# A change to a kernel

A Trainium2 kernel in raw Bass. Each change is traced through the code before it is run; then its result is given, and at the end why.

## The inputs

From the reference program:

~~~python
D_MODEL = 1024
BATCH = 1
SEQ = 256
DEPTH = 1
CHUNK = 64
N_META = 16
Q_BLOCK = 128
N_PAD = Q_BLOCK - N_META
PREFIX = N_PAD + N_META
MIX_WIDTH = D_MODEL
RET_HEADS = 4
RET_DV = (MIX_WIDTH // 2) // RET_HEADS
RET_DK = RET_DV // 2
FOX_HEADS = 8
FOX_DH = (MIX_WIDTH // 2) // FOX_HEADS
D_FF = 2816
CONV_W = 3
ROPE_BASE = 10000.0
EPS = 1e-6
NEG = -1e30
RET_QK = RET_HEADS * RET_DK
RET_V = RET_HEADS * RET_DV
FOX_W = FOX_HEADS * FOX_DH
SPLIT_POINTS = (RET_QK, 2 * RET_QK, 2 * RET_QK + RET_V, 2 * RET_QK + 2 * RET_V,
                2 * RET_QK + 2 * RET_V + FOX_W, 2 * RET_QK + 2 * RET_V + 2 * FOX_W,
                2 * RET_QK + 2 * RET_V + 3 * FOX_W)
IN_WIDTH = 2 * RET_QK + 2 * RET_V + 3 * FOX_W + FOX_HEADS
DEPTH_2 = 2
SB_HEADS = 8
SB_HEAD_DIM = 64
SB_WIDTH = SB_HEADS * SB_HEAD_DIM
CONV_CH = D_MODEL // 2
CONV_K = 31
NORM_EPS = 1e-6
LN_EPS = 1e-5
IN_SIZES = [SB_WIDTH, SB_WIDTH, SB_WIDTH, CONV_CH, CONV_CH, D_MODEL, D_MODEL]
def setup_inputs(seed=0):
    out = dict(first_inputs(seed))
    for name, value in second_inputs(seed + 1).items():
        if name != "x":
            out[name + "_2"] = value
    return out
def setup_inputs(seed=0):
    import zlib
    import numpy as np
    out = dict(_drawn_inputs(seed))
    spreads = {}
    factors = {'ret_norm_g': 5.411,
     'ffn_norm_g': 3.419,
     'conv_b': 5.02,
     'conv_b_2': 3.576,
     'conv_ln_b_2': 6.626}
    for name, (base, spread) in spreads.items():
        noise = np.random.default_rng([zlib.crc32(name.encode()), seed]).standard_normal(out[name].shape)
        drawn = base * np.exp(spread * noise) if base else spread * noise
        out[name] = __import__('jax').numpy.asarray(drawn.astype(out[name].dtype))
    for name, factor in factors.items():
        out[name] = (out[name] * factor).astype(out[name].dtype)
    return out
~~~

## The kernel

This version passes the check below. Parts that the changes do not touch are left out, as marked.

~~~python
from contextlib import ExitStack
import numpy as np
import concourse.bass as bass
from concourse import mybir
F32 = mybir.dt.float32
F32R = mybir.dt.float32r
ALU = mybir.AluOpType
ACT = mybir.ActivationFunctionType
P = 128
D = 1024
DC = D // P
SEQ, META = 256, 16
T = META + SEQ
# ... lines 14 to 17 left out
FOX_H, FOX_DH = 8, 64
SB_H, SB_DH = 8, 64
CONV_W, CONV_K = 3, 31
CC = 4
T_A, T_B = META - CONV_W + 1, META
PAD = 112
EPS, LN_EPS, NEG = 1e-6, 1e-5, -1e30
S8 = DC * P
HALF = FC // 2
S11 = HALF * P
BLK = [(0, 128), (128, 256), (256, 272)]
SB_AT = [0, 272, 416]
# ... lines 30 to 33 left out
RET_FROM = [0, 80, 208]
# ... lines 35 to 40 left out
N_UP, N_DN, N_WO, N_QKV1, N_MIX, N_AC = 11, 4, 2, 6, 9, 2
# ... lines 42 to 57 left out
for name, n in [("later", T), ("mask", FOXW), ("dist", RETW), ("cos", T), ("sin", T), ("prob", 2 * FOXW),
                ("probT", SBW), ("decay", 2 * RETW), ("csum", T), ("wff", DC * FOX_H), ("wffg", DC * FOX_H),
                ("fbias", 1), ("lf", 3 * FOX_H), ("mx", 8), ("nmx", 8), ("rsum", 8), ("rinv", 8)]:
# ... lines 61 to 81 left out
def tap_plan():
    plan, done, last, n = [], [0] * CC, [None] * CC, 0
    for s in range(4 * N_MIX):
        room = 0 if s < 2 else 4 if s < G_GLU else 6 if s % 2 == 0 or s <= SB_FROM else 4
        plan.append([])
        while room and min(done) < CONV_K:
            ready = [c for c in range(CC) if done[c] < CONV_K and s >= 2 * c + 2]
            c = min(ready, key=lambda c: (done[c], c))
            if not ready or (len(ready) == 1 and done[c] == CONV_K):
                break
            plan[-1].append((c, done[c], n, last[c]))
            last[c], done[c], n, room = n, done[c] + 1, n + 1, room - 1
    assert n == CC * CONV_K
    return plan
# ... lines 96 to 101 stand in the diff
def build(nc, hT, meta2, w8, w11, wff, fbias, prm_d, cst1_d, cst_d, outT):
    ctx = ExitStack()
    with ctx:
        def sb(name, shape, dt=F32):
            return ctx.enter_context(nc.sbuf_tensor(name, shape, dt))
        def sem(name):
            return ctx.enter_context(nc.semaphore(name))
        raw = sb("raw", [P, 4, S11])
        whi = sb("whi", [P, 4, S11], F32R)
        wlo = sb("wlo", [P, 4, S11], F32R)
        h = sb("h", [P, DC, T])
        xh = sb("xh", [P, DC, T], F32R)
        xl = sb("xl", [P, DC, T], F32R)
# ... lines 115 to 117 left out
        vT = sb("vT", [P, 3, 512])
# ... lines 119 to 121 left out
        m2 = sb("m2", [P, DC, META])
        acc = sb("acc", [P, T])
# ... lines 124 to 139 left out
        wff_s, wffg = (s1(x).rearrange("p (k n) -> p k n", k=DC) for x in ("wff", "wffg"))
        ff_s, fe_s, csum, fb_s = (s1(x)[0:FOX_H, :] for x in ("ff", "fe", "csum", "fbias"))
# ... lines 142 to 151 left out
        W = [ctx.enter_context(nc.psum_tensor(f"W{i}", [P, 512], F32)) for i in range(4)]
        X = [ctx.enter_context(nc.psum_tensor(f"X{i}", [P, 512], F32)) for i in range(4)]
        raw_landed = [sem(f"raw_landed{j}") for j in range(4)]
        hi_ready = [sem(f"hi_ready{j}") for j in range(4)]
        lo_ready = [sem(f"lo_ready{j}") for j in range(4)]
        mm_done = sem("mm_done")
        evac_done = sem("evac_done")
        xh_ready, xl_ready = sem("xh_ready"), sem("xl_ready")
        sq_ready, acc_done = sem("sq_ready"), sem("acc_done")
        acc_zero = sem("acc_zero")
        stat_mm, var_ready, sqrt_ready, r_ready = (sem(x) for x in ("stat_mm", "var_ready", "sqrt_ready", "r_ready"))
        conv_ready, act_ready = sem("conv_ready"), sem("act_ready")
        up_ready, prod_ready = sem("up_ready"), sem("prod_ready")
        ah_ready, al_ready = sem("ah_ready"), sem("al_ready")
        cv_step = sem("cv_step")
        zero_set = sem("zero_set")
        h_landed = [sem(f"h_landed{i}") for i in range(DC // 2)]
        prm_landed, cst_landed, c1_landed, m2_landed, ff_landed = (
            sem(x) for x in ("prm_landed", "cst_landed", "c1_landed", "m2_landed", "ff_landed"))
        wffg_ready, ff_mm, ff_step, ff_abs, ff_log, lt_mm, lf_ready, c_mm, c_ready = (
            sem(x) for x in ("wffg_ready", "ff_mm", "ff_step", "ff_abs", "ff_log", "lt_mm", "lf_ready", "c_mm", "c_ready"))
        vt_mm, vt_ready = sem("vt_mm"), sem("vt_ready")
        fl_mm, fl_max, fl_exp, fp_step, fp_ready, ft_mm, ft_ready, fo_mm, fo_hi, fo_lo, fl_step = (
            sem(x) for x in ("fl_mm", "fl_max", "fl_exp", "fp_step", "fp_ready", "ft_mm", "ft_ready", "fo_mm",
                             "fo_hi", "fo_lo", "fl_step"))
        rot_step, rot_ready = sem("rot_step"), sem("rot_ready")
        rs_mm, rd_ready, rs_ready, ro_mm, ro_copy, ro_sq, rv_mm, rvar_ready, rsqrt_ready, rn_step, rg_ready, ro_ready, ro_hi, ro_lo = (
            sem(x) for x in ("rs_mm", "rd_ready", "rs_ready", "ro_mm", "ro_copy", "ro_sq", "rv_mm", "rvar_ready",
                             "rsqrt_ready", "rn_step", "rg_ready", "ro_ready", "ro_hi", "ro_lo"))
        trans_done = sem("trans_done")
        glu_sig, u_ready, conv_step = (sem(x) for x in ("glu_sig", "u_ready", "conv_step"))
        v2_mm, v2_ready = sem("v2_mm"), sem("v2_ready")
        z_mm, soft_step, sp_step, keep_ready, cum_mm, arg_ready, attn_ready, o_mm, o_hi, o_lo = (
            sem(x) for x in ("z_mm", "soft_step", "sp_step", "keep_ready", "cum_mm", "arg_ready",
                             "attn_ready", "o_mm", "o_hi", "o_lo"))
        ln_step, ln_sum, ln_mm, ln_cent, ln_sq, ln_var, ln_sqrt, ln_rcp, ln_norm, ln_silu, s_hi, s_lo = (
            sem(x) for x in ("ln_step", "ln_sum", "ln_mm", "ln_cent", "ln_sq", "ln_var", "ln_sqrt", "ln_rcp", "ln_norm",
                             "ln_silu", "s_hi", "s_lo"))
        sig_ready, mix_ready, mix_hi, mix_lo = (
# ... lines 191 to 196 stand in the diff
        K8A, K8S, K11 = (S8, POOL_ALL), (S8, SHARED), (S11, SHARED)
        @block.sync
        def _(sp):
            def load(g, src, j, cols, first=False):
                if not first:
                    sp.wait_ge(hi_ready[j], g)
                    sp.wait_ge(lo_ready[j], g)
                sp.dma_start(raw[:, j, 0:cols], src).then_inc(raw_landed[j], 16)
            def slab8(n):
                return w8[bass.ds(n, 1), :, :].rearrange("a p c -> p (a c)")
            def slab11(n):
# ... lines 208 to 214 left out
            for i in range(DC // 2):
# ... lines 216 to 225 left out
            loads(N_WO, G_WO1, slab8, W8_WO1, S8)
            loads(N_UP, G_UP1, slab8, W8_UP1, S8)
            loads(N_DN, G_DN1, slab11, 0, S11)
            with sp.Fori(0, LAYERS) as l:
# ... lines 230 to 232 left out
                loads(N_MIX, g + L_MIX, slab8, n8 + W8_MIX, S8)
                loads(N_AC, g + L_AC, slab8, n8 + W8_AC, S8)
                loads(N_WO, g + L_WO, slab8, n8 + W8_WO, S8)
# ... lines 236 to 239 left out
            sp.wait_ge(out_ready, DC)
# ... lines 241 to 243 left out
        def _(pool):
            def lo(g, j, cols):
                pool.wait_ge(hi_ready[j], g + 1)
                pool.tensor_tensor(wlo[:, j, 0:cols], raw[:, j, 0:cols], whi[:, j, 0:cols].bitcast(F32),
                                   ALU.subtract).then_inc(lo_ready[j], 1)
# ... lines 249 to 256 left out
            los(N_WO, G_WO1, K8A)
            los(N_UP, G_UP1, K8S)
            los(N_DN, G_DN1, K11)
            with pool.Fori(0, LAYERS) as l:
# ... lines 261 to 263 left out
                los(N_MIX, g + L_MIX, K8A)
                los(N_AC, g + L_AC, K8A)
                los(N_WO, g + L_WO, K8S)
# ... lines 267 to 269 left out
        def _(act):
            def hi(g, j, cols, first=False):
                act.wait_ge(raw_landed[j], 16 * g + 16)
                if not first:
                    act.wait_ge(mm_done, 4 * g + j - 3)
                act.activation(whi[:, j, 0:cols], raw[:, j, 0:cols], ACT.Copy).then_inc(hi_ready[j], 1)
            def hi_ahead(g, j, own, nxt):
                dg, slot, cols, _ = ahead(j, own, nxt)
                hi(g + dg, slot, cols, first=isinstance(g, int) and g + dg == 0)
# ... lines 279 to 283 left out
            def split_x(p, m, t=0):
                act.activation(xh[:, bass.ds(m, 1), t:], h[:, bass.ds(m, 1), t:], ACT.Copy,
                               scale=prm[:, bass.ds(PRM_G + 8 * p + m, 1)]).then_inc(xh_ready, 1)
# ... lines 287 to 296 left out
                                act.wait_ge(conv_ready, c + 1)
                            else:
                                act.wait_ge(evac_done, 4 * (g + i) + j + 1)
                            act.activation(actv[:, b, t:], gate[:, b, 2 + t:T + 2], ACT.Silu).then_inc(act_ready, 1)
                        else:
                            act.wait_ge(prod_ready, FC * f + c + 1)
                            act.activation(ah[:, bass.ds(c, 1), t:], prod[:, b, t:], ACT.Copy).then_inc(ah_ready, 1)
                warm_up(ACT.Silu)
                with act.Fori(0, N_UP - 1) as i:
                    group(i, own, own)
                group(N_UP - 1, own, nxt)
# ... lines 308 to 315 stand in the diff
                        hi_ahead(g + i, j, K11, nxt)
                        if j % 2:
                            residual_tail(p, 2 * i + j // 2, j // 2, 4 * (g + i) + j + 1, t)
                act.preload_act_table_set("sqrt_and_others")
                with act.Fori(0, N_DN - 1) as i:
                    group(i, K11)
                group(N_DN - 1, nxt)
            def out_proj(g, p, own=K8S, t=0, rounded=0):
                act.preload_act_table_set("sqrt_and_others")
                for i in range(N_WO):
                    for j in range(4):
                        if 4 * i + j >= rounded:
                            hi_ahead(g + i, j, own, own if i < N_WO - 1 else K8S)
                        residual_tail(p, 4 * i + j, j % 2, 4 * (g + i) + j + 1, t)
            hi(0, 0, S8, first=True)
            act.wait_ge(prm_landed, 16)
            for m in range(DC):
                act.wait_ge(h_landed[m // 2], 16)
                split_x(0, m)
            for m in range(DC):
# ... lines 336 to 374 left out
            for s in range(4 * N_QKV1):
                if 0 <= s - FOX_FROM - 3 < FOX_H:
# ... lines 377 to 386 left out
                if 0 <= s - FOX_FROM - 1 < FOX_H:
# ... lines 388 to 401 left out
            for hd in range(1, RET_H):
                ret_sqrt(hd)
            act.wait_ge(evac_done, 4 * N_QKV1)
            act.activation(proj[:, RG:RG + 4, :], proj[:, RG:RG + 4, :], ACT.Silu).then_inc(rg_ready, 1)
            for hd in range(RET_H):
                act.wait_ge(ro_ready, hd + 1)
                act.activation(ah[:, hd, :], proj[:, RET_O + hd, :], ACT.Copy).then_inc(ro_hi, 1)
            out_proj(G_WO1, 1, K8A, T_A, rounded=1)
            sqrt_stat(1, T_A)
            ffn_up(G_UP1, 0, K8S, K11, conv=True)
            ffn_down(G_DN1, 2, K8S, T_B)
# ... lines 413 to 420 stand in the diff
                    n = 3 * (SB_H * l + hd)
                    act.wait_ge(z_mm, SB_H * l + hd + 1)
                    if hd:
                        act.wait_ge(keep_ready, SB_H * l + hd)
                    act.activation(soft, X[hd % 2][:, 0:SBW], ACT.Abs).then_inc(soft_step, 1)
                    act.wait_ge(soft_step, n + 1)
                    act.activation(soft, soft, ACT.Exp, scale=-1.0).then_inc(soft_step, 1)
                    act.wait_ge(soft_step, n + 2)
                    act.activation(soft, soft, ACT.Ln, bias=1.0).then_inc(soft_step, 1)
                def weights(hd):
                    act.wait_ge(arg_ready, SB_H * l + hd + 1)
# ... lines 432 to 435 left out
                for s in range(4 * N_MIX):
# ... lines 437 to 447 left out
                    if s == LN_FROM + 6:
                        act.wait_ge(ln_var, l + 1)
                        act.activation(acc[:, :], acc[:, :], ACT.Sqrt).then_inc(ln_sqrt, 1)
# ... lines 451 to 466 left out
                ga = g + N_MIX
                hi_ahead(ga, 0, K8A, K8A)
                act.wait_ge(evac_done, 4 * ga - DC)
                act.activation(proj[:, GSB:GSB + DC, :], proj[:, GSB:GSB + DC, :], ACT.Sigmoid).then_inc(sig_ready, 1)
                hi_ahead(ga, 1, K8A, K8A)
                act.wait_ge(evac_done, 4 * ga)
                act.activation(proj[:, GCV:GCV + DC, :], proj[:, GCV:GCV + DC, :], ACT.Sigmoid).then_inc(sig_ready, 1)
                hi_ahead(ga, 2, K8A, K8A)
                hi_ahead(ga, 3, K8A, K8A)
                for j in range(4):
                    hi_ahead(ga + 1, j, K8A, K8S)
                    for m in (2 * j, 2 * j + 1):
                        act.wait_ge(mix_ready, DC * l + m + 1)
                        act.activation(ah[:, DC + m, :], proj[:, GSB + m, :], ACT.Copy).then_inc(mix_hi, 1)
                out_proj(ga + N_AC, p)
# ... lines 482 to 493 left out
        def _(dve):
            def lo_ahead(g, j, own, nxt):
                dg, slot, cols, pools = ahead(j, own, nxt)
                if slot not in pools:
                    dve.wait_ge(hi_ready[slot], g + dg + 1)
                    dve.tensor_tensor(wlo[:, slot, 0:cols], raw[:, slot, 0:cols], whi[:, slot, 0:cols].bitcast(F32),
                                      ALU.subtract).then_inc(lo_ready[slot], 1)
            def norm_factor(p, t=0):
                dve.wait_ge(stat_mm, p + 1)
                dve.tensor_scalar(rinv[:, t:], X[3][:, t:T], 1.0 / D, EPS, ALU.mult, ALU.add).then_inc(var_ready, 1)
                dve.wait_ge(sqrt_ready, p + 1)
                dve.reciprocal(rinv[:, t:], rinv[:, t:]).then_inc(r_ready, 1)
            def scaled(out, bank, n, t=0):
# ... lines 507 to 513 stand in the diff
            def add_square(p, m, b, t=0, first=False):
                dve.wait_ge(sq_ready, 8 * p + m + 1)
                dve.wait_ge(acc_zero, p + 1)
                if not first:
                    dve.wait_ge(acc_done, 8 * p + m)
                dve.tensor_tensor(acc[:, t:], acc[:, t:], sq[:, b, t:], ALU.add).then_inc(acc_done, 1)
            def residual(p, m, b, bank, n, slabs, coef, t):
                dve.wait_ge(mm_done, n)
# ... lines 522 to 529 stand in the diff
                ta, tb = (T_A, T_B) if conv else (0, 0)
                def group(i, own, nxt):
                    for j in range(4):
                        b, c = j // 2, 2 * i + j // 2
                        n = 4 * (g + i) + j + 1
                        if j == 0:
                            dve.wait_ge(r_ready, p + 1)
                        if j % 2 == 0:
                            scaled(gate[:, b, 2 + ta:T + 2], j, n, ta).then_inc(evac_done, 1)
                        if j % 2 == 0 and conv:
                            dve.wait_ge(evac_done, n)
                            w = [prm[:, bass.ds(PRM_CW1 + CONV_W * c + k, 1)] for k in range(CONV_W)]
                            dve.tensor_scalar(actv[:, b, tb:], gate[:, b, tb:T], w[0], prm[:, bass.ds(PRM_CB1 + c, 1)],
                                              ALU.mult, ALU.add).then_inc(cv_step, 1)
                            dve.wait_ge(cv_step, 2 * c + 1)
                            dve.scalar_tensor_tensor(actv[:, b, tb:], gate[:, b, tb + 1:T + 1], w[1], actv[:, b, tb:],
                                                     ALU.mult, ALU.add).then_inc(cv_step, 1)
                            dve.wait_ge(cv_step, 2 * c + 2)
                            dve.scalar_tensor_tensor(gate[:, b, tb + 2:T + 2], gate[:, b, tb + 2:T + 2], w[2],
                                                     actv[:, b, tb:], ALU.mult, ALU.add).then_inc(conv_ready, 1)
                        if j % 2:
                            scaled(upv[:, tb:], j, n, tb).then_inc(evac_done, 1)
                            dve.wait_ge(evac_done, n)
                            dve.wait_ge(act_ready, FC * f + c + 1)
                            dve.tensor_tensor(prod[:, b, tb:], actv[:, b, tb:], upv[:, tb:], ALU.mult).then_inc(prod_ready, 1)
                        lo_ahead(g + i, j, own, nxt)
                        if j >= 2:
                            cc = 2 * i + j - 2
                            dve.wait_ge(ah_ready, FC * f + cc + 1)
                            dve.tensor_tensor(al[:, bass.ds(cc, 1), tb:], prod[:, j - 2, tb:],
                                              ah[:, bass.ds(cc, 1), tb:].bitcast(F32), ALU.subtract).then_inc(al_ready, 1)
# ... lines 561 to 566 left out
                        lo_ahead(g + i, j, K11, nxt)
                        if j % 2:
                            residual(p, 2 * i + j // 2, j // 2, j - 1, 4 * (g + i) + j + 1, 2, coef, t)
                clear_sum()
                with dve.Fori(0, N_DN - 1) as i:
                    group(i, K11)
                group(N_DN - 1, nxt)
            def out_proj(g, p, own=K8S, t=0):
                clear_sum()
                for i in range(N_WO):
                    for j in range(4):
                        lo_ahead(g + i, j, own, own if i < N_WO - 1 else K8S)
                        residual(p, 4 * i + j, j % 2, j, 4 * (g + i) + j + 1, 1, 1.0, t)
            dve.memset(warm[:, :], 0.0)
            clear_sum()
            dve.memset(s1("mx"), 0.0).then_inc(zero_set, 1)
            dve.memset(s1("rsum"), 1.0).then_inc(zero_set, 1)
            dve.wait_ge(hi_ready[0], 1)
            dve.tensor_tensor(wlo[:, 0, 0:S8], raw[:, 0, 0:S8], whi[:, 0, 0:S8].bitcast(F32),
                              ALU.subtract).then_inc(lo_ready[0], 1)
            dve.wait_ge(prm_landed, 16)
            for m in range(DC):
                dve.wait_ge(h_landed[m // 2], 16)
                take_lo(0, m)
            dve.wait_ge(ff_landed, 32)
            for k in range(DC):
                dve.tensor_scalar(wffg[:, k, :], wff_s[:, k, :], prm[:, PRM_G + k:PRM_G + k + 1], None,
                                  ALU.mult).then_inc(wffg_ready, 1)
            for m in range(DC):
                add_square(0, m, m % 2, first=m == 0)
            def rows(b):
                return BLK[b][1] - BLK[b][0]
            def forget_gates():
                dve.wait_ge(ff_mm, 1)
                dve.tensor_tensor(ff_s, X[2][0:FOX_H, 0:T], rinv[0:FOX_H, :], ALU.mult).then_inc(ff_step, 1)
# ... lines 602 to 608 left out
            def forget_tokens():
                dve.wait_ge(lt_mm, 1)
                for b in range(3):
                    dve.tensor_scalar(lf_s[0:rows(b), FOX_H * b:FOX_H * b + FOX_H], X[2][0:rows(b), FOX_H * b:FOX_H * b + FOX_H],
                                      -1.0 / FOX_DH ** -0.5, None, ALU.mult).then_inc(lf_ready, 1)
            def fox_max(hd):
                dve.wait_ge(fl_mm, hd + 1)
                if hd == 0:
                    dve.wait_ge(zero_set, 2)
# ... lines 618 to 638 left out
            def values_on_tokens(k, b, bank):
                dve.wait_ge(vt_mm, k + 1)
                dve.tensor_copy(vT[0:rows(b), b, :], X[bank][0:rows(b), :]).then_inc(vt_ready, 1)
# ... lines 642 to 671 left out
            for s in range(4 * N_QKV1):
# ... lines 673 to 677 left out
                if s == FOX_FROM:
                    dve.wait_ge(c_mm, 1)
                    dve.tensor_copy(csum, X[2][0:FOX_H, 0:T]).then_inc(c_ready, 1)
                if 0 <= s - FOX_FROM - 2 < FOX_H:
                    fox_probs(s - FOX_FROM - 2)
                if 0 <= s - FOX_FROM - 1 < FOX_H:
# ... lines 684 to 707 left out
                if s == RET_T:
                    dve.wait_ge(fo_mm, FOX_H)
# ... lines 710 to 727 left out
            out_proj(G_WO1, 1, K8A, T_A)
            norm_factor(1, T_A)
            ffn_up(G_UP1, 0, 1, K8S, K11, conv=True)
            ffn_down(G_DN1, 2, K8S, 1.0, T_B)
            dve.wait_ge(m2_landed, 16)
            dve.tensor_copy(h[:, :, 0:META], m2[:, :, :]).then_inc(trans_done, 1)
            norm_factor(2, T_B)
            clear_sum()
            dve.wait_ge(r_ready, 3)
            for m in range(DC + 1):
                if m < DC:
                    dve.scalar_tensor_tensor(h[:, m, META:], h[:, m, META:], prm[:, PRM_G + 16 + m:PRM_G + 17 + m],
                                             rinv[:, META:], ALU.mult, ALU.mult).then_inc(trans_done, 1)
# ... lines 741 to 747 stand in the diff
            def mixer(g, l, p):
                def taps(s):
                    for c, k, own, before in TAPS[s]:
                        w = prm[:, bass.ds(PRM_CW2 + CC * CONV_K * l + CONV_K * c + k, 1)]
                        if k == 0:
                            dve.wait_ge(u_ready, CC * l + c + 1)
                            dve.tensor_scalar(y[:, c, :], u[:, c, 0:T], w, prm[:, bass.ds(PRM_CB2 + CC * l + c, 1)],
                                              ALU.mult, ALU.add).then_inc(conv_step, 1)
                        else:
                            dve.wait_ge(conv_step, CC * CONV_K * l + before + 1)
                            dve.scalar_tensor_tensor(y[:, c, :], u[:, c, k:k + T], w, y[:, c, :], ALU.mult,
# ... lines 759 to 776 left out
                ga = g + N_MIX
                for s in range(4 * N_MIX):
# ... lines 779 to 784 left out
                    if s == LN_FROM:
                        dve.wait_ge(conv_step, CC * CONV_K * (l + 1))
                        dve.tensor_tensor(acc[:, :], y[:, 0, :], y[:, 1, :], ALU.add).then_inc(ln_step, 1)
                        dve.tensor_tensor(sq[:, 0, :], y[:, 2, :], y[:, 3, :], ALU.add).then_inc(ln_step, 1)
                        dve.wait_ge(ln_step, 5 * l + 2)
                        dve.tensor_tensor(acc[:, :], acc[:, :], sq[:, 0, :], ALU.add).then_inc(ln_sum, 1)
# ... lines 791 to 796 left out
                    if s == LN_FROM + 4:
                        dve.wait_ge(ln_sq, CC * (l + 1))
                        dve.tensor_tensor(acc[:, :], u[:, 0, CONV_K - 1:], u[:, 1, CONV_K - 1:], ALU.add).then_inc(ln_step, 1)
                        dve.tensor_tensor(sq[:, 0, :], u[:, 2, CONV_K - 1:], u[:, 3, CONV_K - 1:], ALU.add).then_inc(ln_step, 1)
                        dve.wait_ge(ln_step, 5 * l + 5)
                        dve.tensor_tensor(acc[:, :], acc[:, :], sq[:, 0, :], ALU.add).then_inc(ln_sum, 1)
                    if s == LN_FROM + 6:
                        dve.wait_ge(ln_mm, 2 * l + 2)
                        dve.tensor_scalar(acc[:, :], X[3][:, 0:T], 1.0 / (CC * P), LN_EPS, ALU.mult, ALU.add).then_inc(ln_var, 1)
                    if s == LN_FROM + 7:
                        dve.wait_ge(ln_sqrt, l + 1)
                        dve.reciprocal(sq[:, 0, :], acc[:, :]).then_inc(ln_rcp, 1)
# ... lines 809 to 820 left out
                    elif s < G_QK and s % 2 == 0:
                        dve.wait_ge(mm_done, n)
                        dve.scalar_tensor_tensor(proj[:, QQ + (s - G_V) // 2, :], W[j][:, 0:T], SB_DH ** -0.5, rinv[:, :],
# ... lines 824 to 828 left out
                    if G_V + 1 < s <= G_V + 4:
                        b = s - G_V - 2
                        dve.wait_ge(v2_mm, 3 * l + b + 1)
                        dve.tensor_copy(vT[0:rows(b), b, :], X[1 + b][0:rows(b), :]).then_inc(v2_ready, 1)
# ... lines 833 to 835 left out
                def attn_gate(j):
                    for m in (2 * j, 2 * j + 1):
                        dve.wait_ge(mm_done, 4 * ga + j + 1)
                        dve.wait_ge(sig_ready, 2 * l + 1)
                        ins = dve.tensor_tensor(proj[:, GSB + m, :], W[m % 4][:, 0:T], proj[:, GSB + m, :], ALU.mult)
                    ins.then_inc(evac_done, 1)
# ... lines 842 to 846 left out
                gb = ga + 1
                for j in range(4):
                    lo_ahead(gb, j, K8A, K8S)
                    for m in (2 * j, 2 * j + 1):
                        dve.wait_ge(mm_done, 4 * gb + j + 1)
                        dve.wait_ge(sig_ready, 2 * l + 2)
                        ins = dve.tensor_tensor(proj[:, GCV + m, :], W[m % 4][:, 0:T], proj[:, GCV + m, :], ALU.mult)
                    ins.then_inc(evac_done, 1)
# ... lines 855 to 858 left out
                    for m in (2 * j, 2 * j + 1):
                        dve.wait_ge(mix_hi, DC * l + m + 1)
                        dve.tensor_tensor(al[:, DC + m, :], proj[:, GSB + m, :], ah[:, DC + m, :].bitcast(F32),
                                          ALU.subtract).then_inc(mix_lo, 1)
                out_proj(ga + N_AC, p)
# ... lines 864 to 876 left out
            for m in range(DC):
# ... lines 878 to 880 left out
        def _(pe):
            def emptied(n):
                if not (isinstance(n, int) and n <= 0):
                    pe.wait_ge(evac_done, n)
            def slab(g, j, rhs, out, at=0, start=True, stop=True, each=None):
                pe.wait_ge(lo_ready[j], g + 1)
                for k, (mh, ml) in enumerate(rhs):
                    if each is not None and k >= each[2]:
                        pe.wait_ge(each[0], each[1] + k - each[2] + 1)
                    w = slice((at + k) * P, (at + k + 1) * P)
                    pe.matmul(out, whi[:, j, w], mh, start=start and k == 0, stop=False, skip_group_check=True)
                    pe.matmul(out, whi[:, j, w], ml, start=False, stop=False, skip_group_check=True)
                    ins = pe.matmul(out, wlo[:, j, w], mh, start=False, stop=stop and k == len(rhs) - 1,
                                    skip_group_check=True)
                return ins
            def x_rhs(t=0):
                return [(xh[:, k, t:], xl[:, k, t:]) for k in range(DC)]
            def a_rhs(t=0):
                return [(ah[:, k, t:], al[:, k, t:]) for k in range(FC)]
            X_RHS, A_RHS = x_rhs(), a_rhs()
            def stat(p, t=0):
                pe.wait_ge(acc_done, 8 * p + 8)
                pe.matmul(X[3][:, t:T], ones, acc[:, t:], start=True, stop=True, skip_group_check=True).then_inc(stat_mm, 1)
# ... lines 904 to 915 stand in the diff
                        project(g + i, j, x_rhs(t), t=t)
            def ffn_down(g, f, t=0):
                def group(i, first=False):
                    for j in range(4):
                        half = j % 2
                        if half == 0:
                            emptied(4 * (g + i) + j - 3)
                        slab(g + i, j, a_rhs(t)[half * HALF:(half + 1) * HALF], W[j - half][:, t:T], start=half == 0,
                             stop=half == 1, each=(al_ready, FC * f + half * HALF, 0) if first and j < 2 else None).then_inc(mm_done, 1)
                group(0, first=True)
# ... lines 926 to 935 stand in the diff
                a, e = BLK[b]
                if b < 2:
                    return pe.transpose(out[:, P * c:P * c + P], src[:, a:e], ident)
                return mm(out[0:16, P * c:P * c + P], src[:, a:e], ident, c == 0)
            def forget_logits():
                pe.wait_ge(wffg_ready, DC)
                for k in range(DC):
                    pe.wait_ge(h_landed[k // 2], 16)
                    ins = mm(X[2][0:FOX_H, 0:T], wffg[:, k, :], h[:, k, :], k == 0)
                ins.then_inc(ff_mm, 1)
            def forget_turn():
                pe.wait_ge(ff_step, 3)
                for b, (a, e) in enumerate(BLK):
                    ins = mm(X[2][0:e - a, FOX_H * b:FOX_H * b + FOX_H], ff_s[:, a:e], ident[0:FOX_H, 0:FOX_H], b == 0)
                ins.then_inc(lt_mm, 1)
            def forget_sums():
                pe.wait_ge(lf_ready, 3)
                pe.wait_ge(c1_landed, 16)
                for b, (a, e) in enumerate(BLK):
                    ins = mm(X[2][0:FOX_H, a:T], lf_s[0:e - a, FOX_H * b:FOX_H * b + FOX_H], later[0:e - a, 0:T - a], b == 0)
                ins.then_inc(c_mm, 1)
            def fox_logits(hd):
                c, p0 = hd // 2, 64 * (hd % 2)
                if hd == 0:
                    pe.wait_ge(vt_ready, 3)
                    pe.wait_ge(c_ready, 1)
                else:
                    pe.wait_ge(fl_max, hd)
                pe.wait_ge(evac_done, FK + 2 * c + 1)
                q, k = proj[p0:p0 + 64, FQ + 2 * c, :], proj[p0:p0 + 64, FK + 2 * c, :]
                def bias(out, b, m):
                    return mm(out, ident[0:FOX_H, hd:hd + 1].to_broadcast([FOX_H, m]), csum[:, 0:BLK[b][1]], False)
                mm(X[0][:, 0:128], q[:, 0:128], k[:, 0:128], True)
                mm(X[0][:, 128:384], q[:, 128:256], k[:, 0:256], False)
                bias(X[0][:, 0:128], 0, P)
                bias(X[0][:, 128:384], 1, P)
                mm(X[1][0:16, 0:T], q[:, 256:T], k[:, 0:T], True)
                bias(X[1][0:16, 0:T], 2, 16).then_inc(fl_mm, 1)
            def fox_turn(hd):
# ... lines 975 to 983 left out
                mm(X[2][0:16, 416:432], pb[0:16, 640:656], ident[0:16, 0:16], True).then_inc(ft_mm, 1)
            def fox_values(hd):
# ... lines 986 to 989 left out
                for b in range(3):
                    r = BLK[b][1] - BLK[b][0]
                    ins = mm(X[3][p0:p0 + 64, BLK[b][0]:T], vT[0:r, b, 64 * hd:64 * hd + 64],
                             probT[0:r, SB_AT[b]:SB_AT[b] + T - BLK[b][0]], b == 0)
                ins.then_inc(fo_mm, 1)
            def ret_scores(hd):
                pe.wait_ge(rot_ready, 4)
                if hd == 0:
                    pe.wait_ge(fl_max, FOX_H)
# ... lines 999 to 1003 left out
                for b in range(3):
# ... lines 1005 to 1007 left out
                    for half in range(2):
                        ins = mm(X[min(b, 1)][0:e - a, at:at + w], proj[p0:p0 + 32, ROTK + half, a:e],
                                 proj[p0:p0 + 32, ROTQ + half, RET_FROM[b]:T], b < 2 and half == 0)
                ins.then_inc(rs_mm, 1)
            def ret_values(hd):
                pe.wait_ge(rs_ready, 3 * hd + 3)
                if hd == 0:
                    pe.wait_ge(vt_ready, 6)
                else:
                    pe.wait_ge(ro_sq, hd)
                for b in range(3):
                    r = BLK[b][1] - BLK[b][0]
                    ins = mm(X[2][:, RET_FROM[b]:T], vT[0:r, b, P * hd:P * hd + P],
                             decay[0:r, hd % 2, RET_AT[b]:RET_AT[b] + T - RET_FROM[b]], b == 0)
                ins.then_inc(ro_mm, 1)
            def ret_sums(hd):
                pe.wait_ge(ro_sq, hd + 1)
# ... lines 1025 to 1030 stand in the diff
                    pe.wait_ge(cst_landed, 16)
                    stat(0)
                    forget_logits()
                if s == 4:
                    forget_turn()
                if s == 5:
                    pe.wait_ge(evac_done, FV + CC)
                    for b, bank in enumerate((0, 1, 3)):
                        for c in range(CC):
                            ins = turn(X[bank], c, proj[:, FV + c, :], b)
                        ins.then_inc(vt_mm, 1)
# ... lines 1042 to 1053 stand in the diff
                    pe.wait_ge(fo_lo, CC)
                    pe.wait_ge(rs_ready, 6)
                    for b, bank in enumerate((2, 3, 0)):
                        for c in range(CC):
                            ins = turn(X[bank], c, proj[:, RV + c, :], b)
                        ins.then_inc(vt_mm, 1)
                if RET_S <= s < RET_S + 2:
                    ret_scores(s - RET_S)
                if s >= RET_V:
                    ret_values(s - RET_V)
                if RET_V <= s < RET_V + 2:
# ... lines 1065 to 1070 left out
            fox, ret = a_rhs(T_A)[CC:DC], a_rhs(T_A)[0:CC]
            for j in range(4):
                emptied(4 * G_WO1 + j - 3)
                slab(G_WO1, j, fox, W[j][:, T_A:T], stop=False)
            for j in range(4):
                slab(G_WO1, j, ret, W[j][:, T_A:T], at=CC, start=False,
                     each=(ro_lo, 0, 0) if j == 0 else None).then_inc(mm_done, 1)
            for j in range(4):
                project(G_WO1 + 1, j, fox + ret, t=T_A)
            ffn_up(G_UP1, 1, T_A, T_B)
            ffn_down(G_DN1, 0, T_B)
            stat(2, T_B)
            def mixer(g, l):
                def scores(hd):
# ... lines 1085 to 1090 left out
                    for b in range(3):
                        a, w = P * b, T - P * b
                        ins = mm(X[bank][:, SB_AT[b]:SB_AT[b] + w], kpad[p0:p0 + 64, c, a:a + P],
                                 proj[p0:p0 + 64, QQ + c, a:T], b == 0)
                    ins.then_inc(z_mm, 1)
                def sums(hd):
                    bank = hd % 2
                    pe.wait_ge(keep_ready, SB_H * l + hd + 1)
                    for b in range(3):
                        for jb in range(b, 3):
                            r = BLK[jb][1] - BLK[jb][0]
                            w = T - P * jb
                            ins = mm(X[bank][:, SB_AT[b] + P * (jb - b):SB_AT[b] + P * (jb - b) + w],
                                     (trige if jb == b else ones)[0:r, :], keep[0:r, SB_AT[jb]:SB_AT[jb] + w], False)
                    ins.then_inc(cum_mm, 1)
                def values(hd):
# ... lines 1107 to 1111 left out
                        pe.wait_ge(o_lo, CC * l + c)
                    for b in range(3):
                        r = BLK[b][1] - BLK[b][0]
                        ins = mm(X[2][p0:p0 + 64, P * b:T], vT[0:r, b, 64 * hd:64 * hd + 64],
                                 attn[0:r, SB_AT[b]:SB_AT[b] + T - P * b], b == 0)
                    ins.then_inc(o_mm, 1)
                def channel_sums(k):
                    pe.wait_ge(ln_sum, 2 * l + k)
                    mm(X[3][:, 0:T], ones, acc[:, :], True).then_inc(ln_mm, 1)
                def branch(ga, j, rhs):
                    emptied(4 * ga + j - 1)
# ... lines 1123 to 1132 stand in the diff
                            for c in range(CC):
                                ins = turn(X[1 + b], c, proj[:, VV + c, :], b)
                            ins.then_inc(v2_mm, 1)
                    hd, late = divmod(s - SB_FROM, 2)
                    if not late and 2 <= hd < SB_H + 2:
                        values(hd - 2)
                    if not late and 1 <= hd < SB_H + 1:
                        sums(hd - 1)
                    if not late and 0 <= hd < SB_H:
                        scores(hd)
                    if s == LN_FROM + 1:
                        channel_sums(1)
                    if s == LN_FROM + 5:
                        channel_sums(2)
                ga = g + N_MIX
                pe.wait_ge(o_lo, CC * l + CC)
                for j in range(4):
                    branch(ga, j, A_RHS[0:CC])
# ... lines 1151 to 1157 stand in the diff
                ffn_down(g + L_DNA, 1 + 2 * l)
                mixer(g + L_MIX, l)
                ffn_up(g + L_UPB, p + 1)
                ffn_down(g + L_DNB, 2 + 2 * l)
            stat(3 + 3 * LAYERS)
def tiles(w, cols):
    k = w.shape[0] // P
    return w[:, cols].reshape(k, P, P).transpose(1, 0, 2).reshape(P, k * P)
def chunk_cols(start, n):
    return [np.arange(start + P * c, start + P * c + P) for c in range(n)]
def interleaved(a, b):
# ... lines 1169 to 1172 left out
def down_slabs(w):
    return [tiles(w[half * HALF * P:(half + 1) * HALF * P], c) for c in chunk_cols(0, DC) for half in range(2)]
def branch_slabs(w):
    cols = chunk_cols(0, DC)
# ... lines 1177 to 1204 left out
def kernel(**inputs):
# ... lines 1206 to 1213 left out
    s8 += [tiles(w_out, c) for c in chunk_cols(0, DC)]
    s8 += [tiles(a["w_up"][0], c) for c in interleaved(chunk_cols(0, FC), chunk_cols(FF, FC))]
    s11 = down_slabs(a["w_down"][0])
    for l in range(LAYERS):
        for f in ("ffn1", "ffn2"):
            up = [tiles(w, c) for c in chunk_cols(0, FC) for w in (a[f + "_w_gate_2"][l], a[f + "_w_up_2"][l])]
            if f == "ffn2":
# ... lines 1221 to 1225 left out
                s8 += [tiles(a["w_out_2"][l], c) for c in chunk_cols(0, DC)]
# ... lines 1227 to 1239 left out
    arrays = {
        "hT": np.concatenate([a["meta_tokens"], a["x"][0]], 0).T.reshape(DC, P, T).transpose(1, 0, 2),
        "meta2": a["meta_2"].T.reshape(DC, P, META).transpose(1, 0, 2),
        "w8": np.stack(s8),
        "w11": np.stack(s11),
        "wff": w_in[:, at[7]:].reshape(DC, P, 8).transpose(1, 0, 2),
        "fbias": a["fox_forget_b"].reshape(FOX_H, 1),
# ... lines 1247 to 1254 left out
    out = nc.dram_tensor("out_0", (P, DC, SEQ), F32, kind="ExternalOutput").ap()
# ... lines 1256 to 1259 left out
~~~

## The check

Each version is built for the chip and then run in the instruction-level simulator with its race detector on. The run must end, and the outputs must be finite and agree with the reference within bounds. A version can fail by a data race, a semaphore race, a deadlock, NaN or inf, wrong values, a read of memory that it has not written, or a refusal by the build. The simulator fills memory that was never written with NaN and refuses most reads of bytes that still belong to an earlier tile.

## Change 1, to the kernel above

~~~diff
--- before.py
+++ after.py
@@ -96,6 +96,7 @@
 TAPS = tap_plan()
 FOX_FROM = 7
 RET_S, RET_T, RET_V = 18, 20, 21
+WARM_UP = 6
 FV, FQ, FK, RQ, RK, RV, RG = 0, 4, 5, 12, 14, 16, 20
 ROTQ, ROTK, RET_O, RET_VAR = 0, 2, 12, 4
 VV, QQ, GSB, GCV = 0, 4, 8, 16
@@ -191,6 +192,8 @@
             sem(x) for x in ("sig_ready", "mix_ready", "mix_hi", "mix_lo"))
         out_ready, out_sent = sem("out_ready"), sem("out_sent")
         block = ctx.enter_context(nc.Block())
+        def split_base(p):
+            return 8 * p if isinstance(p, int) and p <= 2 else 8 * p - 8
         POOL_ALL, SHARED = (0, 1, 2, 3), (0, 2)
         def ahead(j, own, nxt):
             return (0, 3, *own) if j == 0 else (1, j - 1, *nxt)
@@ -308,8 +311,9 @@
             def residual_tail(p, m, b, n, t):
                 act.wait_ge(acc_done, 8 * p + m - 1)
                 act.wait_ge(evac_done, n)
-                split_x(p, m, t)
                 square(p, m, b, t)
+                if not (isinstance(p, int) and p == 2):
+                    split_x(p, m, t)
             def ffn_down(g, p, nxt, t=0):
                 def group(i, nxt):
                     for j in range(4):
@@ -413,8 +417,9 @@
             sqrt_stat(2, T_B)
             for m in range(DC):
                 act.wait_ge(trans_done, m + 2)
+                split_x(3, m)
+            for m in range(DC):
                 act.wait_ge(acc_done, 8 * 3 + m - 1)
-                split_x(3, m)
                 square(3, m, m % 2)
             def mixer(g, l, p):
                 def soften(hd):
@@ -507,7 +512,7 @@
                 dve.wait_ge(mm_done, n)
                 return dve.tensor_tensor(out, W[bank][:, t:T], rinv[:, t:], ALU.mult)
             def take_lo(p, m, t=0):
-                dve.wait_ge(xh_ready, 8 * p + m + 1)
+                dve.wait_ge(xh_ready, split_base(p) + m + 1)
                 dve.scalar_tensor_tensor(xl[:, bass.ds(m, 1), t:], h[:, bass.ds(m, 1), t:],
                                          prm[:, bass.ds(PRM_G + 8 * p + m, 1)],
                                          xh[:, bass.ds(m, 1), t:].bitcast(F32), ALU.mult, ALU.subtract).then_inc(xl_ready, 1)
@@ -522,8 +527,9 @@
                 dve.scalar_tensor_tensor(h[:, bass.ds(m, 1), t:], W[bank][:, t:T], coef, h[:, bass.ds(m, 1), t:],
                                          ALU.mult, ALU.add).then_inc(evac_done, slabs)
                 dve.wait_ge(evac_done, n)
-                take_lo(p, m, t)
                 add_square(p, m, b, t)
+                if not (isinstance(p, int) and p == 2):
+                    take_lo(p, m, t)
             def clear_sum():
                 dve.memset(acc[:, :], 0.0).then_inc(acc_zero, 1)
             def ffn_up(g, f, p, own, nxt, conv=False):
@@ -741,7 +747,8 @@
                 if m:
                     dve.wait_ge(trans_done, m + 1)
                     take_lo(3, m - 1)
-                    add_square(3, m - 1, (m - 1) % 2)
+            for m in range(DC):
+                add_square(3, m, m % 2)
             dve.memset(kpad[:, :, T:], 0.0).then_inc(zero_set, 1)
             dve.memset(u[:, :, 0:CONV_K - 1], 0.0).then_inc(zero_set, 1)
             dve.wait_ge(zero_set, 4)
@@ -904,12 +911,27 @@
             def project(g, j, rhs, each=None, behind=3, t=0):
                 emptied(4 * g + j - behind)
                 slab(g, j, rhs, W[j][:, t:T], each=each).then_inc(mm_done, 1)
+            def first_pair(g, rhss, each, behind=(3, 3), t=(0, 0)):
+                for j in range(2):
+                    emptied(4 * g + j - behind[j])
+                    pe.wait_ge(lo_ready[j], g + 1)
+                for k in range(DC):
+                    pe.wait_ge(each[0], each[1] + k + 1)
+                    w = slice(k * P, k * P + P)
+                    for j in range(2):
+                        mh, ml = rhss[j][k]
+                        out = W[j][:, t[j]:T]
+                        pe.matmul(out, whi[:, j, w], mh, start=k == 0, stop=False, skip_group_check=True)
+                        pe.matmul(out, whi[:, j, w], ml, start=False, stop=False, skip_group_check=True)
+                        ins = pe.matmul(out, wlo[:, j, w], mh, start=False, stop=k == DC - 1, skip_group_check=True)
+                        if k == DC - 1:
+                            ins.then_inc(mm_done, 1)
             def ffn_up(g, p, ta=0, tb=0):
-                for j in range(4):
+                first_pair(g, (x_rhs(ta), x_rhs(tb)), (xl_ready, split_base(p)), t=(ta, tb))
+                stat(p, ta)
+                for j in range(2, 4):
                     t = tb if j % 2 else ta
-                    project(g, j, x_rhs(t), each=(xl_ready, 8 * p, 0) if j == 0 else None, t=t)
-                    if j == 0:
-                        stat(p, ta)
+                    project(g, j, x_rhs(t), t=t)
                 with pe.Fori(1, N_UP) as i:
                     for j in range(4):
                         t = tb if j % 2 else ta
@@ -926,10 +948,9 @@
                 with pe.Fori(1, N_DN) as i:
                     group(i)
             def out_proj(g, rhs, ready, behind=(3, 3, 3, 3)):
-                for i in range(N_WO):
-                    for j in range(4):
-                        project(g + i, j, rhs, each=ready if i == 0 and j == 0 else None,
-                                behind=3 if i else behind[j])
+                first_pair(g, (rhs, rhs), ready, behind)
+                for n in range(2, 4 * N_WO):
+                    project(g + n // 4, n % 4, rhs, behind=behind[n] if n < 4 else 3)
             def mm(out, lhsT, rhs, start):
                 return pe.matmul(out, lhsT, rhs, start=start, stop=True, skip_group_check=True)
             def turn(out, c, src, b):
@@ -1025,6 +1046,9 @@
                 if hd:
                     pe.wait_ge(rvar_ready, hd)
                 mm(X[3][:, 0:T], ones, sq[:, hd % 2, :], True).then_inc(rv_mm, 1)
+            pe.wait_ge(acc_zero, 1)
+            for _ in range(WARM_UP):
+                mm(X[0][:, 0:T], acc[:, 0:P], acc[:, :], True)
             for s in range(4 * N_QKV1):
                 project(s // 4, s % 4, X_RHS, each=(xl_ready, 0, 0) if s == 0 else None)
                 if s == 2:
@@ -1042,12 +1066,12 @@
                 if s == FOX_FROM - 1:
                     forget_sums()
                 hd = s - FOX_FROM
+                if 0 <= hd < FOX_H:
+                    fox_logits(hd)
                 if 0 <= hd - 3 < FOX_H:
                     fox_values(hd - 3)
                 if 0 <= hd - 2 < FOX_H:
                     fox_turn(hd - 2)
-                if 0 <= hd < FOX_H:
-                    fox_logits(hd)
                 if s == RET_T:
                     pe.wait_ge(evac_done, RV + CC)
                     pe.wait_ge(ft_ready, 2 * FOX_H)
@@ -1123,10 +1147,10 @@
                     for half in range(2):
                         ins = slab(ga, j, rhs, W[(2 * j + half) % 4][:, 0:T], at=CC * half)
                     ins.then_inc(mm_done, 1)
-                for s in range(4 * N_MIX):
-                    project(g + s // 4, s % 4, X_RHS, each=(xl_ready, 8 * (4 + 3 * l), 0) if s == 0 else None)
-                    if s == 0:
-                        stat(4 + 3 * l)
+                first_pair(g, (X_RHS, X_RHS), (xl_ready, split_base(4 + 3 * l)))
+                stat(4 + 3 * l)
+                for s in range(2, 4 * N_MIX):
+                    project(g + s // 4, s % 4, X_RHS)
                     if s == G_V + 1:
                         pe.wait_ge(evac_done, 4 * g + G_V)
                         for b in range(3):
@@ -1151,7 +1175,7 @@
                 pe.wait_ge(s_lo, CC * l + CC)
                 for j in range(4):
                     branch(ga + 1, j, A_RHS[CC:2 * CC])
-                out_proj(ga + N_AC, A_RHS[DC:2 * DC], (mix_lo, DC * l, 0), behind=(1, 2, 2, 3))
+                out_proj(ga + N_AC, A_RHS[DC:2 * DC], (mix_lo, DC * l), behind=(1, 2, 2, 3))
             with pe.Fori(0, LAYERS) as l:
                 g, p = G_LAYER + PER_LAYER * l, 4 + 3 * l
                 ffn_up(g + L_UPA, p - 1)
~~~

### Trace

1. Hunks in order.
 - `WARM_UP = 6`: constant.
 - `split_base(p)`: base count for `xh_ready`/`xl_ready`; 8p for an int p <= 2, else 8p-8.
 - ACT `residual_tail`: `square` before `split_x`, and no split for p == 2 (`sq`, `xh`, `h`).
 - ACT p = 3: all splits, then all squares.
 - DVE `take_lo`: wait uses `split_base`. DVE `residual`: `add_square` first, no `take_lo` for p == 2.
 - DVE p = 3: `add_square` in a loop of its own.
 - PE `first_pair`: slabs 0 and 1 interleaved over k into `W[0]`, `W[1]`; `ffn_up`, `out_proj` and the mixer use it, with `stat` after both slabs.
 - PE warm-up: six matmuls, `acc` by `acc` into `X[0]`, after `acc_zero`.
 - PE: `fox_logits` ahead of `fox_values` and `fox_turn`.

2. Split counts. Splits now run for p = 0, 1, 3, 4, ... so `xh_ready` stands at 0, 8, 16, 24 before them. `split_base` gives 0, 8, 16, and for the symbolic 4+3l at l = 0, 32-8 = 24. The symbolic p-1 in `ffn_up(g + L_UPA, p - 1)` gives 24-8 = 16 at l = 0. `xl_ready` follows the same counts. PE asks for 8 in `ffn_up(G_UP1, 1, ...)`. All agree.

3. Was the p = 2 split needed? `split_x(3, m)` and `take_lo(3, m)` overwrite every block before PE next reads `xh`/`xl`: after `ffn_down(G_DN1)` comes only `stat(2, T_B)`, then the layer's `ffn_up`. `sq_ready` and `acc_done` keep eight per p, because `square` and `add_square` stay. Closed.

4. p = 3 order. `trans_done` is 1 after the `m2` copy and m+2 after block m. ACT `split_x(3, 0)` waits for 2; DVE at m = 1 waits for 2, then `take_lo(3, 0)` waits for `xh_ready` 17. At m = 8 the wait is 9 and 24. Neither side needs a square yet. The squares then wait for `acc_done` 23, 24, 25, ..., 30; add m waits for `sq_ready` 25+m and, with `first` false, `acc_done` 24+m. Square 2 reuses `sq[:, 0]` after add 0 (25). `acc_zero` must be 4: the start, `out_proj`, `ffn_down` and the clear after `norm_factor(2)` make 4. No cycle.

5. Swapped residual order. DVE raises `evac_done`, then waits for `sq_ready`; ACT waits for `evac_done` n, squares, then splits. ACT needs nothing of DVE between square and split, so `take_lo` gets its `xh_ready`. For p == 2 the later DVE write of `h` follows `add_square`, which waited for the square's read of `h`. Closed.

6. `first_pair`: could waiting early for slot 1 deadlock? `hi_ahead(g-1, 2)` makes hi of (g, 1), whose wait `mm_done >= 4*g + 1 - 3` is the preceding group's slot 1. That hi and its lo are issued before the final residual tails of the preceding phase, so they need nothing from slab (g, 0). Every `xl_ready` of the phase likewise comes from the earlier phase's residuals. `mm_done` rises for j = 0, then j = 1, each on its last matmul; the Trainium skill on TensorE says MATMULs start and complete in program order. The two open groups lie in different banks, so neither `start` clears the other's bits, as the Trainium skill on PSUM describes zero regions per bank. For conv, `t=(ta, tb)` matches the old j%2 choice.

7. `out_proj` with `behind=(1,2,2,3)`: j = 0 and j = 1 both wait for `evac_done` 4g-1. Branch j = 2 of the preceding group filled `W[0]`, `W[1]`, and its evacuation is that count. Slabs 2 and 3 wait for 4g. `mix_lo` runs DC*l+1 to DC*l+8. hi of slot 1 comes at ACT j = 2, before the mix waits of that j. Closed.

8. Mixer from s = 2: is a step lost at s = 0 or 1? `proj` indices VV 0, QQ 4, GSB 8 and `wait_ge(evac_done, 4 * g + G_V)` at `G_V + 1` put `G_V` behind the V slabs, so not at 0. `tap_plan` gives no room below s = 2 and tests `s < G_GLU` after that. The constants are left out, but nothing printed puts an interlude at s = 0 or 1. The `stat` move is harmless: evacuations wait for `r_ready`, and slabs 2 and 3 need only earlier evacuations.

9. `fox_logits` earlier: it writes `X[0]`, `X[1]`; turn and values write `X[2]`, `X[3]`. Its own waits are `fl_max` hd and, at hd = 0, `vt_ready` 3 and `c_ready` 1. `ret_scores(0)` reuses X[0] and X[1] on `fl_max` alone, which shows `fl_max` as their release. At hd = 2 the new order has logits wait for `fl_max` 2 before PE issues turn(0). DVE shows `fox_probs(s - FOX_FROM - 2)` before the hd-1 branch; that branch's body is left out. Probs needs the exponentials, not this step's turn. No printed line makes a cycle.

10. Warm-up operands. `pe.wait_ge(acc_zero, 1)` orders the reads behind `dve.memset(acc[:, :], 0.0)`, so no unwritten bytes. Operands are F32, lhsT [128,128], rhs [128,272], output 1088 bytes in one bank; `stat` already uses F32 `acc` as rhs. `X[0]` is next written by PE itself with start set. Legal.

11. Who writes `acc` next? Is that write ordered behind the six reads? DVE runs `add_square(0, 0, 0, first=True)`: `wait_ge(sq_ready, 1)`, `wait_ge(acc_zero, 1)`, no `acc_done` wait, then `tensor_tensor(acc[:, t:], acc[:, t:], sq...)`. `acc_zero` is DVE's own. The warm-up matmuls carry no `then_inc`, and the earliest printed PE increment is `mm_done` at the end of `project(0, 0)`.

12. Could `sq_ready` carry a PE event? ACT's printed start is `hi(0, 0, S8, first=True)`, `prm_landed`, `h_landed`, `split_x(0, m)`, then a loop over m whose body is left out. The hi of group 0 skip the `mm_done` wait; the first `mm_done` wait would belong to group 1, in the slab loop. DVE's own earlier waits are `hi_ready[0]`, `prm_landed`, `h_landed`, `xh_ready`, `ff_landed`: DMA and ACT only. So nothing printed puts the six PE reads of `acc` before DVE's write. Time probably separates them, since `h` must land first, but no semaphore does. The following `stat(0)` waits for `acc_done` 8, which orders only a later read.

13. Weighing. The counts, the pair interleave and the fox order hold on the printed lines. The one fault is a write-after-read on `acc`: warm-up matmuls on PE against `add_square(0, 0)` on DVE. The warm-up product is never read, so values would not suffer; a detector working from semaphore order should report it near the start, ahead of anything else. Doubt remains if the detector goes by simulated time, or if the omitted ACT loop waits for PE. Forecast: a data race on `acc`.

Verdict before the run: it fails with a data race (chance of passing: 27 in 100).

### Result

The version failed with a data race.

~~~text
RaceCondition: Single-core race (core 0)
WRITE(acc) without proper synchronization with prior op READ(acc) which is PE instruction #6, but this WRITE is only synchronized with PE instructions through #0.
Prior Instruction I-5944 :  PE Matmult out=[dt.float32@X0_set:[[512, 128], [1, 272]]] in=[dt.float32@acc_set:[[272, 128], [1, 272]], dt.float32@acc_set:[[272, 128], [1, 128]]] start_tensor_calc=True stop_tensor_calc=True tile_size=(128, 128) tile_position=(0, 0) 
Current Instruction I-2745 : DVE TensorTensor wait:S[acc_zero]>=1 out=[dt.float32@acc_set:[[272, 128], [1, 272]]] in=[dt.float32@acc_set:[[272, 128], [1, 272]], dt.float32@sq_set:[[544, 128], [1, 272]]] op=AluOpType.add  update:S[acc_done]++1
~~~

## Trying a fix

Steps 10 to 13 found this. The message's READ(acc), PE instruction #6, is a warm-up Matmult; its WRITE(acc), I-2745, is `add_square(0, 0)`, waiting on `acc_zero` and synchronized with PE only through #0. A completion count on the final warm-up matmul, awaited by DVE, is missing.

~~~diff
--- before.py
+++ after.py
@@ -167,4 +167,5 @@
         cv_step = sem("cv_step")
         zero_set = sem("zero_set")
+        warm_done = sem("warm_done")
         h_landed = [sem(f"h_landed{i}") for i in range(DC // 2)]
         prm_landed, cst_landed, c1_landed, m2_landed, ff_landed = (
@@ -599,4 +600,5 @@
                 dve.tensor_scalar(wffg[:, k, :], wff_s[:, k, :], prm[:, PRM_G + k:PRM_G + k + 1], None,
                                   ALU.mult).then_inc(wffg_ready, 1)
+            dve.wait_ge(warm_done, 1)
             for m in range(DC):
                 add_square(0, m, m % 2, first=m == 0)
@@ -1049,5 +1051,6 @@
             pe.wait_ge(acc_zero, 1)
             for _ in range(WARM_UP):
-                mm(X[0][:, 0:T], acc[:, 0:P], acc[:, :], True)
+                ins = mm(X[0][:, 0:T], acc[:, 0:P], acc[:, :], True)
+            ins.then_inc(warm_done, 1)
             for s in range(4 * N_QKV1):
                 project(s // 4, s % 4, X_RHS, each=(xl_ready, 0, 0) if s == 0 else None)
~~~

Matmuls complete in order, so the sixth one's increment covers all six reads, and DVE's wait puts every later write of `acc` behind them. PE needs only `acc_zero` 1 for it, raised by DVE's first `clear_sum()`, so no cycle forms. One more semaphore should fit. The remaining risk is a second fault, hidden so far, in the reordered residuals or the earlier `fox_logits`, whose left-out partners cannot be checked. Chance of passing: 85 in 100.

The patched version passed the check.

The run confirms that the wait on `warm_done` closes the reported race without a deadlock, and that no further fault shows; the patched version was not run on a chip. The patch cures the fault and keeps all six warm-up matmuls. It gives up DVE's freedom to start its first sum while they still read `acc`. The wait could equally stand inside `add_square` under `first`.

## Why change 1 failed

The deciding rule, from the message and the code: a write needs a semaphore path from every earlier read of those bytes by another engine, whether or not the result of the read is used.

Without the warm-up, no printed PE read of `acc` precedes this write, so the same `add_square` lines were safe.

On a chip, likely only the checker objects: no printed line reads the warm-up result in `X[0]`, and in the failing version the DVE sum does not depend on PE. This assumes the transposes that next fill `X[0]` overwrite; their flags are not printed, and no chip was run.

The trace in hindsight. Steps 11 and 12 decided it. Step 12 leaned on a left-out ACT loop; the message settles that doubt, and step 13's about the detector, since it counts semaphore order.

Step 9, "on `fl_max` alone": false; `ret_scores` also waits for `rot_ready` 4, and further lines are left out. Its list of `fox_logits` waits omits `evac_done` at `FK + 2 * c + 1`, which is 6 at hd 0.

Step 10, "next written by PE itself with start set": not shown; the next printed write of `X[0]` is `turn` at s == 5 with b = 0, a `pe.transpose` given no start argument.

Step 6, "Every `xl_ready` of the phase likewise comes from the earlier phase's residuals": false for the first `ffn_up` of layer 0, whose `xl_ready` counts come from `take_lo(3, m - 1)` in the `trans_done` loop; that loop does not wait for this `first_pair` either.

Steps 8 and 9 rested partly on left-out lines; the patched version keeps those edits and passes.

To carry over. When a change adds reads of a buffer that another engine writes later, as these warm-up matmuls do, find the next such write and check that a semaphore path, directly or through other engines, leads from the completion of the reads to it, even if the result of the reads is discarded. A wait that stands earlier in the writing engine's program serves as well as one on the write itself.
